# A change to a kernel

A Trainium2 kernel in raw Bass. Each change is traced through the code before it is run; then its result is given, and at the end why.

## The inputs

From the reference program:

~~~python
D_MODEL = 1024
BATCH = 1
SEQ = 2048
DEPTH = 1
GRID_W = 64
HEAD_DIM = 64
N_Q_HEADS = 8
N_KV_HEADS = 2
Q_PER_KV = N_Q_HEADS // N_KV_HEADS
ATTN_WIDTH = N_Q_HEADS * HEAD_DIM
KV_WIDTH = N_KV_HEADS * HEAD_DIM
N_FOURIER_GROUPS = 4
FOURIER_GROUP_DIM = 128
FOURIER_WIDTH = N_FOURIER_GROUPS * FOURIER_GROUP_DIM
IN_WIDTH = ATTN_WIDTH + 2 * KV_WIDTH + FOURIER_WIDTH + 2 * D_MODEL
ROPE_THETA = 10000.0
ROPE_PAIRS_PER_AXIS = HEAD_DIM // 4
Q_BLOCK = 128
D_FF = 2816
CONV_WIDTH = 3
NORM_EPS = 1e-6
kernel_name = "hybrid_gqa_fnet_convffn_block"
_drawn_inputs = setup_inputs
def setup_inputs(seed: int = 0) -> dict:
    key = jax.random.key(seed)
    ks = jax.random.split(key, 19)
    L = DEPTH
    def nrm(k, shape, scale):
        return jax.random.normal(k, shape, jnp.float32) * scale
    return {
        "x": nrm(ks[0], (BATCH, SEQ, D_MODEL), 1.0),
        "c": nrm(ks[1], (BATCH, D_MODEL), 1.0),
        "w_ada": nrm(ks[2], (L, D_MODEL, 6 * D_MODEL), 0.5 * D_MODEL ** -0.5),
        "b_ada": nrm(ks[3], (L, 6 * D_MODEL), 0.01),
        "mix_pre_g": 1.0 + nrm(ks[4], (L, D_MODEL), 0.02),
        "w_in": nrm(ks[5], (L, D_MODEL, IN_WIDTH), D_MODEL ** -0.5),
        "q_norm_g": 1.0 + nrm(ks[6], (L, HEAD_DIM), 0.02),
        "k_norm_g": 1.0 + nrm(ks[7], (L, HEAD_DIM), 0.02),
        "b_gate": nrm(ks[8], (L, 2 * D_MODEL), 0.01),
        "w_attn_branch": nrm(ks[9], (L, ATTN_WIDTH, D_MODEL), ATTN_WIDTH ** -0.5),
        "w_fourier_branch": nrm(ks[10], (L, FOURIER_WIDTH, D_MODEL), FOURIER_WIDTH ** -0.5),
        "w_out": nrm(ks[11], (L, D_MODEL, D_MODEL), D_MODEL ** -0.5),
        "mix_post_g": 1.0 + nrm(ks[12], (L, D_MODEL), 0.02),
        "ffn_pre_g": 1.0 + nrm(ks[13], (L, D_MODEL), 0.02),
        "w_up": nrm(ks[14], (L, D_MODEL, 2 * D_FF), D_MODEL ** -0.5),
        "conv_w": nrm(ks[15], (L, CONV_WIDTH, 2 * D_FF), CONV_WIDTH ** -0.5),
        "conv_b": nrm(ks[16], (L, 2 * D_FF), 0.01),
        "w_down": nrm(ks[17], (L, D_FF, D_MODEL), D_FF ** -0.5),
        "ffn_post_g": 1.0 + nrm(ks[18], (L, D_MODEL), 0.02),
    }
def setup_inputs(seed=0):
    import zlib
    import numpy as np
    out = dict(_drawn_inputs(seed))
    spreads = {}
    factors = {'b_ada': 3.787,
     'mix_pre_g': 8.0,
     'q_norm_g': 8.0,
     'k_norm_g': 8.0,
     'b_gate': 38.752,
     'mix_post_g': 8.0,
     'ffn_pre_g': 19.392,
     'conv_b': 40.302,
     'ffn_post_g': 33.136}
    for name, (base, spread) in spreads.items():
        noise = np.random.default_rng([zlib.crc32(name.encode()), seed]).standard_normal(out[name].shape)
        drawn = base * np.exp(spread * noise) if base else spread * noise
        out[name] = __import__('jax').numpy.asarray(drawn.astype(out[name].dtype))
    for name, factor in factors.items():
        out[name] = (out[name] * factor).astype(out[name].dtype)
    return out
~~~

## The kernel

This version passes the check below. Parts that the changes do not touch are left out, as marked.

~~~python
import math
from contextlib import ExitStack
import numpy as np
import concourse.bass as bass
from concourse import mybir
F32 = mybir.dt.float32
F32R = mybir.dt.float32r
ALU = mybir.AluOpType
ACT = mybir.ActivationFunctionType
AX = mybir.AxisListType
P = 128
D = 1024
S = 2048
# ... lines 14 to 16 left out
NB = S // BLK
HD = 64
NH = 8
NQC = NH * HD // P
NKV = 2
NG = 4
# ... lines 23 to 29 left out
K1 = N1 // 2 + 1
# ... lines 31 to 41 left out
    def sem(self, name):
        handle = self.ctx.enter_context(self.nc.semaphore(f"{self.tag}_{name}"))
        self.sem_nums.append(handle.num)
        return handle
# ... lines 46 to 58 left out
            def _(sp):
                sp.dma_start(ident[:], ident_d).then_inc(loaded, 16)
                sp.wait_ge(loaded, 16)
            @block.vector
            def _(dve):
                dve.memset(ones[:], 1.0)
        return loaded.num
class Ada:
    KINDS = ("shift", "scale", "gate")
    def __init__(self, r, slots, parts, c_act, w_ada, b_cols, b_ada, pre_g, post_g, ones, mod, gate_rows):
# ... lines 69 to 74 left out
        self.gains = r.sb("ada_gains", [P, 2, KD])
# ... lines 76 to 84 left out
    def load_small(self, sp):
        sp.dma_start(self.bias[:], self.b_cols).then_inc(self.s_small, 16)
        sp.dma_start(self.gains[:], self.pre_g).then_inc(self.s_small, 16)
    def load(self, sp, i, first=0, last=KD):
# ... lines 89 to 94 left out
    def load_row(self, sp, i):
        part = self.parts[i]
        before = self.gates.index(part)
        if before:
            sp.wait_ge(self.s_out, 16 * before)
        sp.dma_start(self.brow[:], self.b_ada[:, part * D:(part + 1) * D].broadcast_to([P, D])).then_inc(self.s_row, 16)
        j = part // 3
# ... lines 102 to 117 left out
    def over_partitions(self, pe, i):
        pe.wait_ge(self.s_acc, KD * (i + 1))
        acc = self.acc[:, i % 2, :]
        if self.parts[i] % 3 == 2:
            if self.gates.index(self.parts[i]):
# ... lines 123 to 131 left out
    def finish(self, dve, i):
        part = self.parts[i]
        j, kind = part // 3, self.KINDS[part % 3]
        dve.wait_ge(self.s_sum, i + 1)
        if kind == "gate":
            dve.wait_ge(self.s_row, 32 * (self.gates.index(part) + 1))
# ... lines 138 to 142 left out
        dst = self.mod[:, 2 * j + 1, :] if kind == "shift" else self.col[:]
        dve.tensor_tensor(dst, self.ps_col[:, KD * i:KD * (i + 1)], self.bias[:, part * KD:(part + 1) * KD], ALU.add)\
            .then_inc(self.s_fin, 1)
        if kind == "scale":
            dve.wait_ge(self.s_fin, 2 * i + 1)
            dve.scalar_tensor_tensor(self.mod[:, 2 * j, :], self.col[:], 1.0, self.gains[:, j, :], ALU.add, ALU.mult)\
# ... lines 149 to 151 left out
def norm_phase(nc, tag, x_d, nblocks, ident, scale, shift, hT_hi, hT_lo, make_ada=None, c_d=None, c_act=None,
# ... lines 153 to 156 left out
    with Res(nc, tag) as r:
# ... lines 158 to 165 left out
        if make_ada:
            s_c, s_silu = r.sem("c_loaded"), r.sem("silu")
# ... lines 168 to 174 left out
        def low_part(engine, n, done):
            b, k = divmod(n, KD)
            cols = slice(b * BLK, (b + 1) * BLK)
            engine.wait_ge(s_hi, n + 1)
            engine.tensor_tensor(hT_lo[:, k, cols], full[:, n % RING, :], hT_hi[:, k, cols], ALU.subtract).then_inc(done, 1)
        with r.block() as block:
            @block.sync
            def _(sp):
                def load_x(b):
                    if b >= 2:
                        sp.wait_ge(s_tr, (b - 1) * KD)
                    for j in range(TB):
                        sp.dma_start(x[b % 2][:, j, :], x_d[b * TB + j]).then_inc(s_x[b % 2][j], 16)
                if make_ada:
                    sp.dma_start(c_raw[:], c_d).then_inc(s_c, 16)
                    ada.load(sp, 0, 0, 4)
                    load_x(0)
                    ada.load(sp, 0, 4)
                    ada.load_small(sp)
                    ada.load(sp, 1)
                else:
                    load_x(0)
                if wu:
                    for j in range(2):
                        wu.load(sp, 0, j)
                for b in range(1, nblocks):
                    load_x(b)
            @block.scalar
            def _(act):
# ... lines 204 to 212 left out
                if make_ada:
                    act.wait_ge(s_c, 16)
# ... lines 215 to 264 left out
            def _(pool):
                for n in range(nblocks * KD):
                    if n % KD not in ON_DVE:
                        low_part(pool, n, s_lo_pool)
            @block.tensor
            def _(pe):
                if make_ada:
                    ada.over_partitions(pe, 0)
                for b in range(nblocks):
                    pe.wait_ge(s_xn, (b + 1) * TB)
                    for k in range(KD):
                        n = b * KD + k
                        if make_ada and n == RING:
                            ada.over_partitions(pe, 1)
                        if n >= RING:
                            pe.wait_ge(s_full, n - RING + 1)
                        for j in range(TB):
                            m = pe.transpose(ps[:, n % RING, j * P:(j + 1) * P], x[b % 2][:, j, k * P:(k + 1) * P], ident[:])
                        m.then_inc(s_tr, 1)
def f_phase(nc, w_f, hT_hi, hT_lo, f_d, make_ada):
    with Res(nc, "fin") as r:
# ... lines 286 to 296 left out
        with r.block() as block:
            @block.sync
            def _(sp):
                for k in range(KD):
                    if k >= WS:
                        sp.wait_ge(s_lo, k - WS + 1)
                    sp.dma_start(w_st[:, k % WS, :], w_f[k]).then_inc(s_w[k % WS], 16)
                ada.load_small(sp)
                for i in range(4):
                    ada.load(sp, i)
                    if ada.parts[i] in ada.gates:
                        ada.load_row(sp, i)
                        ada.store_row(sp, i)
                sp.wait_ge(ada.s_out, 32)
                for i in range(4):
                    sp.wait_ge(s_out[i], 16 * NT // 4)
            @block.vector
            def _(dve):
                for k in range(KD):
                    dve.wait_ge(s_w[k % WS], 16 * (k // WS + 1))
                    dve.tensor_copy(w_hi[:, k, :], w_st[:, k % WS, :]).then_inc(s_hi, 1)
                    dve.wait_ge(s_hi, k + 1)
                    dve.tensor_tensor(w_lo[:, k, :], w_st[:, k % WS, :], w_hi[:, k, :], ALU.subtract).then_inc(s_lo, 1)
                for i in range(4):
                    ada.accumulate(dve, i)
                    ada.finish(dve, i)
            @block.scalar
            def _(act):
                for t in range(NT):
                    act.wait_ge(s_mm, t + 1)
                    if t >= 4:
                        act.wait_ge(s_out[t % 4], 16 * (t // 4))
                    act.activation(out[:, t % 4, :], ps[:, t % 4, :], ACT.Copy).then_inc(s_ev, 1)
                    act.wait_ge(s_ev, t + 1)
                    act.dma_start(f_d[t], out[:, t % 4, :]).then_inc(s_out[t % 4], 16)
            @block.tensor
            def _(pe):
                for t in range(NT):
                    if t in ADA_AT:
                        ada.over_partitions(pe, ADA_AT.index(t))
                    if t >= 4:
                        pe.wait_ge(s_ev, t - 3)
                    for k in range(KD):
                        if t == 0:
                            pe.wait_ge(s_lo, k + 1)
                        cols = slice(t * P, (t + 1) * P)
                        m = product3(pe, ps[:, t % 4, :], hT_hi[:, k, cols], hT_lo[:, k, cols],
                                     w_hi[:, k, :], w_lo[:, k, :], k == 0, k == KD - 1)
                    m.then_inc(s_mm, 1)
def proj_phase(nc, w_z, hT_hi, hT_lo, b_gate, qk_g, rope_cos, rope_sin, swap_d, head_mean_d, ident, f_d, qkv_d, gates_d,
               z_d, kv_d):
    NQKV = NQC + 2
    C1, C2, C3 = (math.cos(2 * math.pi * n / N1) for n in (1, 2, 3))
# ... lines 350 to 353 left out
    with Res(nc, "proj") as r:
# ... lines 355 to 359 left out
        cos, sin = side[:, 0, :], side[:, 1, :]
        bg = r.sb("bg", [P, 2 * KD])
        gains = r.sb("gains", [P, NQC + 1])
        v_st = r.sb("v_st", [P, BLK])
        swap, head_mean = v_st[:, 0:P], v_st[:, P:2 * P]
# ... lines 365 to 368 left out
        z, eo, z_hi, z_lo = (side[:, a, :].rearrange("p (n c) -> p n c", n=N1) for a in range(4))
        z_hi, z_lo = z_hi.bitcast(F32R), z_lo.bitcast(F32R)
        k_st = r.sb("k_st", [P, NKV, BLK])
        kv = r.sb("kv", [P, NKV, 2, BLK], F32R)
# ... lines 373 to 375 left out
        s_c, s_eps, s_bcol = r.sem("consts"), r.sem("eps_written"), r.sem("bias_at_hand")
        s_w = [r.sem(f"w_loaded{i}") for i in range(2)]
        s_hi, s_lo, s_mm, s_zg, s_ms, s_std, s_rot, s_out, s_rope = (
            r.sem(n) for n in ("w_hi_made", "w_lo_made", "products", "zg_sq", "mean_swap", "root", "rotated", "v_or_gate", "rope"))
        s_f, s_dft, s_z, s_zst = (r.sem(n) for n in ("f_loaded", "dft_steps", "z_split", "z_stored"))
        s_k, s_v, s_tr, s_kv, s_kvst = (r.sem(n) for n in ("k_loaded", "v_loaded", "v_turned", "kv_steps", "kv_stored"))
        s_st = [r.pool_dma_sem(f"stored{n}") for n in range(NB)]
# ... lines 383 to 395 stand in the diff
                        sp.wait_ge(s_lo, 2 * i + u + 1)
                        load(2 * i + u + 2, u)
                def load_f(g):
                    src = f_d.rearrange("t p c -> p t c")[:, :, bass.ds(g * P, P)]
                    sp.dma_start(z, src).then_inc(s_f, 16)
                def load_kv(g):
                    cols = bass.ds(g * BLK, BLK)
                    sp.dma_start(v_st[:], qkv_d[NQC + 1][:, cols]).then_inc(s_v, 16)
                    for a in range(NKV):
                        for half in range(2):
                            sp.dma_start(k_st[half * HD:(half + 1) * HD, a, :],
                                         qkv_d[NQC, a * HD:(a + 1) * HD][:, cols]).then_inc(s_k, 16)
                def store_kv(g):
                    sp.wait_ge(s_kv, KVS * (g + 1))
                    for a in range(NKV):
                        sp.dma_start(kv_d[a][:, :, bass.ds(g * BLK, BLK)], kv[:, a].bitcast(F32)).then_inc(s_kvst, 16)
# ... lines 412 to 416 left out
                def body(g, first, last):
                    for j in range(PER):
# ... lines 419 to 424 left out
                        if j == 2:
                            sp.wait_ge(s_z, 2 * (g + 1))
                            for part, src in enumerate((z_hi, z_lo)):
                                at = z_d[part, bass.ds(g, 1)].rearrange("o p c -> (o p) c")
                                sp.dma_start(at, side[:, 2 + part, :]).then_inc(s_zst, 16)
# ... lines 430 to 437 left out
                sp.wait_ge(s_kvst, 16 * NKV * NG)
            @block.gpsimd
            def _(pool):
                with pool.Fori(0, NQC + 1) as c:
                    for n in range(NB):
                        pool.wait_ge(s_rot, 4 * c + n + 1)
                        pool.dma_start(qkv_d[bass.ds(c, 1), :, n * BLK:(n + 1) * BLK], out[:, n, :]).then_inc(s_st[n], 16)
                for n in range(NB):
                    pool.wait_ge(s_out, n + 1)
                    pool.dma_start(qkv_d[NQC + 1, :, n * BLK:(n + 1) * BLK], out[:, n, :]).then_inc(s_st[n], 16)
                with pool.Fori(0, 2 * KD) as g:
                    for n in range(NB):
                        pool.wait_ge(s_out, 4 * g + 4 + n + 1)
                        pool.dma_start(gates_d[n, bass.ds(g, 1), :, :], out[:, n, :]).then_inc(s_st[n], 16)
                for n in range(NB):
                    pool.wait_ge(s_st[n], 16 * NC)
            @block.scalar
            def _(act):
# ... lines 456 to 464 left out
                act.wait_ge(s_c, 16 * 6)
                act.wait_ge(s_eps, 1)
                for c in range(NQC + 1):
# ... lines 468 to 470 left out
                    for n in range(NB):
# ... lines 472 to 474 left out
                        act.activation(zg[:, n % 2, :], ps[:, n, :], ACT.Copy, scale=gains[:, c:c + 1])
# ... lines 476 to 489 left out
                with act.Fori(0, KD - 1) as i:
                    for u in range(2):
                        next_hi(2 * i + NQKV + u, i + NQKV // 2, u)
                        act.activation(bcol[:, u:u + 1], bg[:, bass.ds(2 * i + u, 1)], ACT.Copy).then_inc(s_bcol, 1)
# ... lines 494 to 496 left out
                chunk_out(NC - 2, ACT.Sigmoid, bias=bg[:, 2 * KD - 2:2 * KD - 1])
                chunk_out(NC - 1, ACT.Sigmoid, bias=bg[:, 2 * KD - 1:2 * KD])
            @block.vector
            def _(dve):
# ... lines 501 to 505 left out
                dve.wait_ge(s_c, 16 * 6)
                for c in range(NQC + 1):
                    lo_part(c + 1, (c + 1) % 2)
                    for n in range(NB):
# ... lines 510 to 515 left out
                        dve.tensor_tensor(rc, ps_sw[:, n % 2, :], sin[:, cols], ALU.mult).then_inc(s_rope, 1)
                        dve.tensor_tensor(zc, zc, cos[:, cols], ALU.mult).then_inc(s_rope, 1)
# ... lines 518 to 538 left out
                (p1, q1), (p2, q2), (p3, q3) = pq[1:]
# ... lines 540 to 573 left out
                def dft_odd_im():
                    axpy(u, C2, q2, o(4))
                    axpy(v, C2, q2, o(4), ALU.subtract)
# ... lines 577 to 586 left out
                def split_z(first):
                    if not first:
                        dve.wait_ge(s_zst, 32 * group)
                    dve.tensor_copy(z_hi, z).then_inc(s_z, 1)
                    dve.wait_ge(s_z, 2 * group + 1)
                    dve.tensor_tensor(z_lo, z, z_hi, ALU.subtract).then_inc(s_z, 1)
                def split_kv(g, first):
                    src = ps_sw[:, 0, :].rearrange("p (t a d) -> p a t d", a=NKV, d=HD)
                    dve.wait_ge(s_tr, g + 1)
                    dve.wait_ge(s_k, 64 * (g + 1))
                    if not first:
                        dve.wait_ge(s_kvst, 16 * NKV * g)
                    for a in range(NKV):
                        at = kv[:, a, 1, :].rearrange("p (t c) -> p t c", c=P)
                        dve.tensor_copy(at[:, :, 0:HD], src[:, a]).then_inc(s_kv, 1)
                        dve.tensor_copy(kv[:, a, 0, :], k_st[:, a, :]).then_inc(s_kv, 1)
                        dve.wait_ge(s_kv, KVS * g + 4 * a + 2)
                        dve.tensor_tensor(at[:, :, HD:P], src[:, a], at[:, :, 0:HD], ALU.subtract).then_inc(s_kv, 1)
                        dve.tensor_tensor(kv[HD:P, a, 0, :], k_st[HD:P, a, :], kv[HD:P, a, 0, :], ALU.subtract)\
                            .then_inc(s_kv, 1)
                def quarter(g, first):
                    nonlocal group, n
                    group, n = g, 0
                    for j, work in enumerate((dft_even, dft_odd_re, dft_odd_im, lambda: split_kv(g, first))):
# ... lines 611 to 619 left out
            @block.tensor
            def _(pe):
                def block_products(n, u):
                    for k in range(KD):
                        m = product3(pe, ps[:, n, :], w_hi[u][:, k, :], w_lo[u][:, k, :],
                                     hT_hi[:, k, n * BLK:(n + 1) * BLK], hT_lo[:, k, n * BLK:(n + 1) * BLK],
# ... lines 626 to 637 stand in the diff
                        if c:
                            pe.wait_ge(s_zg, 4 * (c - 1) + n + 1)
                        if c <= NQC and n >= 2:
                            rope_products(c, n - 2)
                        if c and n < 2:
                            rope_products(c - 1, n + 2)
# ... lines 644 to 666 left out
def fourier_phase(nc, head0, z_d, t_pos, t_chan, qkv_d, kv_d, ident, yT_d):
    with Res(nc, "fft") as r:
        z_hi, z_lo = (r.sb(n, [P, 2, N1, P], F32R) for n in ("z_hi", "z_lo"))
        tp_st = r.sb("tp_st", [P, K1, 3 * P])
        tp_hi, tp_lo = (r.sb(n, [P, K1, 3 * P], F32R) for n in ("tp_hi", "tp_lo"))
        tc_st = r.sb("tc_st", [P, 3 * P])
        tc_hi, tc_lo = (r.sb(n, [P, 3 * P], F32R) for n in ("tc_hi", "tc_lo"))
        g_hi, g_lo = (r.sb(n, [P, 2, 2, K1, P], F32R) for n in ("g_hi", "g_lo"))
        yT = r.sb("yT", [P, 2, S])
# ... lines 676 to 682 stand in the diff
            r.sem(n) for n in ("tc_loaded", "table_steps", "g", "g_hi_made", "g_lo_made", "y", "y_copied"))
        NBK = (K1 + 1) // 2
        PIECES = [(0, 3, False), (3, 3, False), (6, 3, False), (1, 4, True), (5, 3, True)]
        NY = len(PIECES)
        steps = [("G", 0, k) for k in range(K1)]
        for g in range(1, NG):
# ... lines 689 to 694 stand in the diff
        def width(b):
            return min(2, K1 - 2 * b)
        with r.block() as block:
            @block.sync
            def _(sp):
# ... lines 700 to 708 stand in the diff
                for k in range(0, K1, 3):
                    sp.dma_start(tp_st[:, k:k + 3, :], t_pos[:, k:k + 3, :]).then_inc(s_tp[k // 3], 16)
                    if k == 0:
                        load_z(0)
                load_q(sp, head0, qkv_d, 0)
                sp.dma_start(head0.kmax[:, 0, :].bitcast(F32), kv_d[0, :, 0, :]).then_inc(head0.s_km, 16)
                sp.dma_start(tc_st[:], t_chan).then_inc(s_tc, 16)
                load_z(1)
                sp.dma_start(head0.kmax[:, 1, :].bitcast(F32), kv_d[1, :, 0, :]).then_inc(head0.s_km, 16)
                load_kv(sp, head0, head0.kv, 0, kv_d, 0)
                sp.wait_ge(head0.s_q2, NB)
                load_q(sp, head0, qkv_d, 1)
                for g in range(NG):
                    if g + 2 < NG:
                        load_z(g + 2)
                    store_y(g)
                place_row(sp, head0, 0, head0.q2, 0)
                for i in range(2):
                    sp.wait_ge(s_out[i], 16 * NG // 2)
            @block.scalar
            def _(act):
                def high_part(g, b):
                    act.wait_ge(s_g, NBK * g + b + 1)
                    if g >= 2:
                        act.wait_ge(s_y, NY * (g - 1))
                    m = width(b)
                    act.activation(g_hi[:, g % 2, :, 2 * b:2 * b + m, :].rearrange("p c k m -> p k c m"),
                                   ps_g[:, (NBK * g + b) % 2, 0:m * 2 * P].rearrange("p (k c m) -> p k c m", k=m, c=2),
                                   ACT.Copy).then_inc(s_ghi, 1)
                def copy_y(g, j):
                    kk, m, mirrored = PIECES[j]
                    at = yT[:, g % 2, :].rearrange("p (k2 k1) -> p k1 k2", k1=N1)
                    act.wait_ge(s_y, NY * g + j + 1)
                    if g >= 2:
                        act.wait_ge(s_out[g % 2], 16 * (g // 2))
                    src = ps_y[:, (NY * g + j) % 4, 0:m * P].rearrange("p (k m) -> p k m", k=m)
                    dst = at[:, kk:kk + m, :]
                    if mirrored:
                        dst = at[:, N1 - kk - m + 1:N1 - kk + 1, :][:, ::-1, ::-1]
                    act.activation(dst, src, ACT.Copy).then_inc(s_yev, 1)
                for kind, g, i in steps:
                    if kind == "Y":
# ... lines 751 to 756 stand in the diff
                    dve.tensor_copy(hi, src).then_inc(s_tabs, 1)
                    dve.wait_ge(s_tabs, 2 * n + 1)
                    dve.tensor_tensor(lo, src, hi, ALU.subtract).then_inc(s_tabs, 1)
                def split_q(piece):
                    cols = slice(piece * BLK, (piece + 1) * BLK)
                    dve.tensor_copy(head0.q1[:, cols], head0.q_st[:, cols]).then_inc(head0.s_q1, 1)
                    dve.wait_ge(head0.s_q1, piece + 1)
                    dve.tensor_tensor(head0.q2[0:HD, cols], head0.q_st[0:HD, cols], head0.q1[0:HD, cols], ALU.subtract)\
                        .then_inc(head0.s_q2, 1)
# ... lines 766 to 770 left out
                                      ps_g[:, c % 2, 0:m * 2 * P].rearrange("p (k c m) -> p k c m", k=m, c=2),
                                      g_hi[:, g % 2, :, 2 * b:2 * b + m, :].rearrange("p c k m -> p k c m"),
                                      ALU.subtract).then_inc(s_glo, 1)
                def read_max(m):
                    dve.wait_ge(head0.s_m, m + 1)
                    dve.tensor_reduce(head0.mx[:, m:m + 1], ps_m[:, m % 2, :], AX.X, ALU.max).then_inc(head0.s_mr, 1)
# ... lines 777 to 787 stand in the diff
                        read_max(m)
# ... lines 789 to 796 stand in the diff
                dve.wait_ge(head0.s_mt, 1)
                dve.tensor_scalar(head0.mrow[:], ps_m[0:NT, 0, 0:P], -1.0, None, ALU.mult).then_inc(head0.s_mc, 1)
            @block.tensor
# ... lines 800 to 807 stand in the diff
                        pe.wait_ge(s_tabs, 2 * k + 2)
                    at = ps_g[:, c % 2, (k % 2) * 2 * P:(k % 2 + 1) * 2 * P]
                    imag = 0 < k < K1 - 1
                    q = product3(pe, at, z_hi[:, g % 2, k, :], z_lo[:, g % 2, k, :], tp_hi[:, k, P:3 * P],
                                 tp_lo[:, k, P:3 * P], True, not imag)
                    if imag:
                        q = product3(pe, at, z_hi[:, g % 2, 8 + k, :], z_lo[:, g % 2, 8 + k, :], tp_hi[:, k, 0:2 * P],
                                     tp_lo[:, k, 0:2 * P], False, True)
                    if k % 2 or k == K1 - 1:
                        q.then_inc(s_g, 1)
                def y_products(g, j):
# ... lines 819 to 822 left out
                    if n == 0:
                        pe.wait_ge(s_tabs, 2 * K1 + 2)
                    if n >= 4:
                        pe.wait_ge(s_yev, n - 3)
                    sine = slice(2 * P, 3 * P) if mirrored else slice(P, 2 * P)
                    at = ps_y[:, n % 4, 0:m * P]
                    product3(pe, at, tc_hi[:, 0:P], tc_lo[:, 0:P], g_hi[:, g % 2, 0, kk:kk + m, :],
                             g_lo[:, g % 2, 0, kk:kk + m, :], True, False)
                    product3(pe, at, tc_hi[:, sine], tc_lo[:, sine], g_hi[:, g % 2, 1, kk:kk + m, :],
                             g_lo[:, g % 2, 1, kk:kk + m, :], False, True).then_inc(s_y, 1)
                def max_scores(m):
                    tile, quarter = divmod(m, NB)
                    if m == 0:
                        pe.wait_ge(head0.s_km, 16)
                    if quarter == 0 and tile % (NT // NB) == 0:
                        pe.wait_ge(head0.s_q1, tile // (NT // NB) + 1)
                    if m >= 2:
                        pe.wait_ge(head0.s_mr, m - 1)
                    pe.matmul(ps_m[:, m % 2, :], head0.q1[:, tile * P:(tile + 1) * P],
                              head0.kmax[:, 0, quarter * BLK:(quarter + 1) * BLK], start=True, stop=True)\
                        .then_inc(head0.s_m, 1)
                for n, (kind, g, i) in enumerate(steps):
                    (g_products if kind == "G" else y_products)(g, i)
                    for m in maxima[n]:
                        max_scores(m)
                pe.wait_ge(head0.s_m2, 1)
                pe.transpose(ps_m[0:NT, 0, 0:P], head0.mx2[:], ident[:]).then_inc(head0.s_mt, 1)
                pe.wait_ge(head0.s_km, 16 * NKV)
class Head0:
    def __init__(self, r):
        self.kv = r.sb("kv", [P, 3, S], F32R)
        self.kmax = r.sb("kmax", [P, NKV, S], F32R)
        self.q_st = r.sb("q_st", [P, S])
        self.q1, self.q2 = r.sb("q1", [P, S], F32R), r.sb("q2", [P, S], F32R)
        self.mx, self.mx2, self.mrow = r.sb("mx", [P, NM]), r.sb("mx2", [P, NT]), r.sb("mrow", [NT, P], F32R)
        self.s_q, self.s_km, self.s_zero = r.sem("q_loaded"), r.sem("kmax_loaded"), r.sem("constant_rows")
        self.s_kv = [r.sem(f"kv_loaded{i}") for i in range(2)]
        self.s_row = [r.sem(f"row_placed{i}") for i in range(2)]
        self.s_q1, self.s_q2 = r.sem("q1_made"), r.sem("q2_made")
        self.s_m, self.s_mr, self.s_m2 = r.sem("max_scores"), r.sem("max_read"), r.sem("max_of_row")
        self.s_mt, self.s_mc = r.sem("max_turned"), r.sem("max_row")
def load_q(sp, head0, qkv_d, h):
    for half in range(2):
        src = qkv_d[h // 2, (h % 2) * HD:(h % 2 + 1) * HD, :]
        sp.dma_start(head0.q_st[half * HD:(half + 1) * HD, :], src).then_inc(head0.s_q, 16)
def load_kv(sp, head0, slot, u, kv_d, g):
    sp.dma_start(slot[:, 0:2, :].bitcast(F32), kv_d[g]).then_inc(head0.s_kv[u], 16)
    sp.dma_start(slot[0:HD, 2, :].bitcast(F32), kv_d[g, 0:HD, 0, :]).then_inc(head0.s_kv[u], 16)
# ... lines 871 to 882 stand in the diff
    ST = NB * KP
    LAG = 4
    LO_LAG = 2
    FIRST, LAST = 1, 27
    subs = [[] for _ in range(ST)]
    for m in range(NM):
        subs[FIRST + m * (LAST + 1 - FIRST) // NM].append(m)
    SPLIT = [0, 5, 11, 17]
    SCALE = HD ** -0.5
    with Res(nc, "att") as r:
        kmax, q_st, mx, mx2, mrow = head0.kmax, head0.q_st, head0.mx, head0.mx2, head0.mrow
        kv = [head0.kv, r.sb("kv1", [P, 3, S], F32R)]
        q1 = [head0.q1, r.sb("q1_1", [P, S], F32R)]
        q2 = [head0.q2, r.sb("q2_1", [P, S], F32R)]
# ... lines 897 to 907 left out
        s_q, s_kv, s_zero, s_q1, s_q2 = head0.s_q, head0.s_kv, head0.s_zero, head0.s_q1, head0.s_q2
# ... lines 909 to 914 left out
        def wait_low(engine, h, s):
# ... lines 916 to 918 left out
            if kp == KP - 1:
                engine.wait_ge(s_lo_pool, NB * h + qb + 1)
            else:
                engine.wait_ge(s_lo, KA * (NB * h + qb) + kp + 1)
        with r.block() as block:
            @block.sync
            def _(sp):
                def store(h, qb, first=False):
                    sp.wait_ge(s_oc, NB * h + qb + 1)
                    at = o_d[:, bass.ds(h, 1), :, qb * BLK:(qb + 1) * BLK]
                    for half in range(2):
                        sp.dma_start(at[half:half + 1].rearrange("a h d q -> (a h d) q"),
                                     o_sb[half * HD:(half + 1) * HD, qb % 2, :]).then_inc(s_st[qb % 2], 16)
# ... lines 932 to 934 left out
                def body(h, u, is_first, has_next):
                    if has_next:
                        if not is_first:
                            sp.wait_ge(s_pv, ST * h)
                        load_kv(sp, head0, kv[1 - u], 1 - u, kv_d, (h + 1) * NKV // NH)
# ... lines 940 to 946 left out
                    if has_next:
                        place_row(sp, head0, h + 1, q2[1 - u], 1 - u)
# ... lines 949 to 955 left out
            def _(act):
# ... lines 957 to 983 left out
                def split_q_hi(h, u, piece):
                    cols = slice(piece * BLK, (piece + 1) * BLK)
                    if piece == 0:
                        act.wait_ge(s_q, 32 * (h + 1))
# ... lines 988 to 990 left out
                def body(h, u, first_head=False, has_next=True):
                    for s in range(ST):
                        if has_next and s in SPLIT:
                            split_q_hi(h + 1, 1 - u, SPLIT.index(s))
# ... lines 995 to 1014 left out
            def _(pool):
                def body(h, first_head):
                    for qb in range(NB):
                        for kp in range(1, KA):
                            s = qb * KP + kp
                            n = KA * (NB * h + qb)
                            pool.wait_ge(s_exp, ST * h + s + 1)
                            if kp == 1:
                                if not (first_head and qb < 2):
                                    pool.wait_ge(s_sum, NB * h + qb - 1)
                                pool.tensor_tensor(acc[:, qb % 2, :], prob[:, (s - 1) % 8, :], prob[:, s % 8, :],
                                                   ALU.add).then_inc(s_add, 1)
                            else:
                                pool.wait_ge(s_add, n + kp - 1)
                                pool.tensor_tensor(acc[:, qb % 2, :], acc[:, qb % 2, :], prob[:, s % 8, :],
                                                   ALU.add).then_inc(s_add, 1)
                        pool.wait_ge(s_add, n + KA - 1)
                        pool.tensor_tensor(acc[:, qb % 2, 0:BLK], acc[:, qb % 2, 0:BLK], acc[:, qb % 2, BLK:2 * BLK],
                                           ALU.add).then_inc(s_add, 1)
                        s = qb * KP + KP - 1
                        pool.wait_ge(s_hi, ST * h + s + 1)
                        pool.tensor_tensor(prob_lo[:, s % 4, :], prob[:, s % 8, :], prob_hi[:, s % 4, :], ALU.subtract)\
                            .then_inc(s_lo_pool, 1)
                body(0, True)
                with pool.Fori(1, NH) as h:
                    body(h, False)
            @block.vector
            def _(dve):
                def split_q_lo(h, u, piece):
                    cols = slice(piece * BLK, (piece + 1) * BLK)
                    dve.wait_ge(s_q1, NB * h + piece + 1)
                    dve.tensor_tensor(q2[u][0:HD, cols], q_st[0:HD, cols], q1[u][0:HD, cols], ALU.subtract)\
# ... lines 1047 to 1063 left out
                def body(h, u, first_head, has_next):
                    for s in range(ST):
                        if has_next and s == 0:
                            dve.wait_ge(s_q, 32 * (h + 2))
# ... lines 1068 to 1076 left out
                        if has_next:
                            if s in SPLIT:
                                split_q_lo(h + 1, 1 - u, SPLIT.index(s))
# ... lines 1080 to 1085 left out
                constant_rows(dve, head0, kv[1], q2[1], 1)
# ... lines 1087 to 1097 left out
            def _(pe):
                def scores(h, u, s):
# ... lines 1100 to 1104 left out
                    for j in range(2):
                        keys = slice((2 * kp + j) * P, (2 * kp + j + 1) * P)
                        at = ps_s[:, s % 2, j * BLK:(j + 1) * BLK]
                        pe.matmul(at, kv[u][:, 0, keys], q1[u][:, cols], start=True, stop=False)
                        m = pe.matmul(at, kv[u][:, 2, keys], q2[u][:, cols], start=False, stop=True)
                    m.then_inc(s_s, 1)
                def maxima(h, u, m, g):
# ... lines 1112 to 1115 left out
                    pe.matmul(ps_m[:, m % 2, :], q1[u][:, tile * P:(tile + 1) * P],
                              kmax[:, g, quarter * BLK:(quarter + 1) * BLK], start=True, stop=True).then_inc(s_m, 1)
# ... lines 1118 to 1121 left out
                def pv(h, u, s):
# ... lines 1123 to 1128 left out
                    for j in range(2):
                        t = 2 * kp + j
                        v = kv[u][:, 1, t * P:(t + 1) * P]
                        for part, src in enumerate((prob_hi, prob_lo)):
                            m = pe.matmul(ps_o[:], v, src[:, s % 4, j * BLK:(j + 1) * BLK],
                                          start=t == 0 and part == 0, stop=t == NT - 1 and part == 1)
                    m.then_inc(s_pv, 1)
                def row_sum(h, qb, s):
# ... lines 1137 to 1145 left out
                    for j in range(2):
                        for part, src in enumerate((prob_hi, prob_lo)):
                            m = pe.matmul(ps_r[:], ones_r[:], src[:, s % 4, j * BLK:(j + 1) * BLK], start=False,
                                          stop=j == 1 and part == 1)
                    m.then_inc(s_sum, 1)
                def body(i, u, has_next, first_head=False):
# ... lines 1152 to 1155 left out
                    g = ((h + 1) * NKV // NH) if isinstance(h, int) else bass.ds((h + 1) // (NH // NKV), 1)
# ... lines 1157 to 1180 left out
def merge_phase(nc, x_d, w_branch, w_out_d, o_d, sums_d, rec_d, yT_d, gates_d, gate_rows, x1_d, first_sem, kept):
# ... lines 1182 to 1184 left out
    with Res(nc, "merge") as r:
# ... lines 1186 to 1212 left out
        with r.block() as block:
            @block.sync
            def _(sp):
                def load_w(src, i, u, first):
                    if not first:
                        sp.wait_ge(s_wlo, 2 * i + u - 1)
                    sp.dma_start(w_st[:, u, :], src).then_inc(s_w[u], 16)
# ... lines 1220 to 1223 left out
                def load_o(b, second=st_b):
# ... lines 1225 to 1227 left out
                    for half, dst in ((0, st_a), (1, second)):
                        for t in range(2):
                            src = o_d[half].rearrange("(c t) d s -> t d c s", t=2)[t][:, :, cols]
                            sp.dma_start(dst[t * HD:(t + 1) * HD, :, :], src).then_inc(s_o, 16)
                def load_rec(b, dst):
                    for t in range(2):
                        src = rec_d.rearrange("(c t) s -> t c s", t=2)[t:t + 1, :, bass.ds(b * BLK, BLK)]
                        sp.dma_start(dst[t * HD:(t + 1) * HD, :, :], src.broadcast_to([HD, KB, BLK])).then_inc(s_rb, 16)
# ... lines 1236 to 1285 left out
            def _(pool):
                with pool.Fori(0, NB) as b:
                    for j in range(TB):
                        pool.wait_ge(s_x1, TB * b + j + 1)
                        pool.dma_start(x1_d[bass.ds(TB * b + j, 1), :, :].rearrange("o p d -> (o p) d"), x1[:, j % 2, :])\
                            .then_inc(s_st[j % 2], 16)
                for i in range(2):
                    pool.wait_ge(s_st[i], 16 * NT // 2)
            @block.scalar
            def _(act):
                def hi_part(dst, i, u):
                    act.wait_ge(s_w[u], 16 * i + 16)
                    act.activation(dst, w_st[:, u, :], ACT.Copy).then_inc(s_whi, 1)
# ... lines 1299 to 1326 left out
            def _(dve):
                def branch_lo(b, m):
                    piece = KD * b + m
                    dve.wait_ge(s_whi, piece + 1)
# ... lines 1331 to 1346 left out
                def split_acts(b, part):
                    n = AS * b
                    if part == 1:
# ... lines 1350 to 1357 left out
                    if part == 2:
# ... lines 1359 to 1529 left out
            def _(pool):
                pool.memset(y[:], 0.0).then_inc(s_init, 1)
                pool.memset(u[:, :, 0:2], 0.0).then_inc(s_init, 1)
                pool.memset(u[:, :, HALF + 2:HALF + 3], 0.0).then_inc(s_init, 1)
                def kept_columns(p, v):
                    if half == 0:
                        pool.wait_ge(s_glo, p + 1)
                    elif not isinstance(p, int):
                        pool.wait_ge(s_dn, tiles * (p - 1))
                    for kept, whole in ((gc_hi, g_hi), (gc_lo, g_lo)):
                        kept = kept[:, bass.ds(p, 1), :].rearrange("p o c -> p (o c)")
                        if half == 0:
                            m = pool.tensor_copy(kept, whole[:, v, HALF:HALF + G0])
                        else:
                            m = pool.tensor_copy(whole[:, v, 0:G0], kept)
                    m.then_inc(s_gc, 1)
                kept_columns(0, 0)
                kept_columns(1, 1)
                with pool.Fori(1, NP // 2) as i:
                    for v in range(2):
                        kept_columns(2 * i + v, v)
                for t in range(tiles):
                    pool.wait_ge(s_n, t + 1)
                    pool.wait_ge(s_x[t % 3], 16 * (t // 3 + 1))
                    pool.tensor_tensor(y[:, t, :], y[:, t, :], x1[t % 3], ALU.add).then_inc(s_o, 1)
# ... lines 1555 to 1701 left out
def program(nc, x, c, w_ada, b_cols, b_ada, pre_g, post_g, w_f, w_z, b_gate, qk_g, w_branch, w_out, w_up, conv, w_dn,
            t_pos, t_chan, rope_cos, rope_sin, swap, head_mean, ident_d, out, scratch_kind="Internal"):
# ... lines 1704 to 1710 left out
    z_d = scratch("z", [2, NG, P, N1 * P])
    kv_d = scratch("kv", [NKV, P, 2, S])
    o_d = scratch("o", [2, NH, HD, S])
# ... lines 1714 to 1716 left out
    with Res(nc, "keep") as keep:
# ... lines 1718 to 1724 left out
        with Res(nc, "h1") as h1:
# ... lines 1726 to 1729 left out
            kept = proj_phase(nc, w_z, h_hi, h_lo, b_gate, qk_g, rope_cos, rope_sin, swap, head_mean, ident, f_d,
                              qkv_d, gates_d, z_d, kv_d)
        with Res(nc, "head0") as shared:
            head0 = Head0(shared)
            fourier_phase(nc, head0, z_d, t_pos, t_chan, qkv_d, kv_d, ident, yT_d)
            attention_phase(nc, head0, qkv_d, kv_d, ident, ones, o_d, sums_d)
# ... lines 1736 to 1746 left out
def tables():
    n2, k2 = np.arange(P)[:, None], np.arange(P)[None, :]
    pos = np.empty((K1, P, 3, P))
    for k1 in range(K1):
        a = 2 * np.pi * ((n2 * (k1 + N1 * k2)) % S) / S
        pos[k1, :, 0], pos[k1, :, 1], pos[k1, :, 2] = np.sin(a), np.cos(a), -np.sin(a)
    a = 2 * np.pi * ((n2 * k2) % P) / P
    chan = np.stack([np.cos(a), np.sin(a), -np.sin(a)], 1) / math.sqrt(S * P)
    grid_w, pairs = 64, HD // 4
# ... lines 1756 to 1760 left out
    swap = np.zeros((P, P))
    swap[np.arange(P) ^ 1, np.arange(P)] = 1.0
    head_mean = np.kron(np.eye(2), np.full((HD, HD), 1.0 / HD))
    made = {"t_pos": pos.transpose(1, 0, 2, 3).reshape(P, K1, 3 * P), "t_chan": chan.reshape(P, 3 * P), "rope_cos": np.cos(ang),
            "rope_sin": sign * np.sin(ang), "swap": swap, "head_mean": head_mean, "ident_d": np.eye(P)}
    return {k: np.ascontiguousarray(v.astype(np.float32)) for k, v in made.items()}
def layouts(a):
    w_in = a["w_in"][0].reshape(KD, P, -1)
    o1 = NH * HD
    o3 = o1 + 2 * NKV * HD
# ... lines 1771 to 1778 left out
    bga, bgf = by_channel(a["b_gate"][0, :D]), by_channel(a["b_gate"][0, D:])
# ... lines 1780 to 1785 left out
    laid = {
# ... lines 1787 to 1795 left out
        "b_gate": np.stack([bga, bgf], 2).reshape(P, 2 * KD),
        "qk_g": np.stack([q_g] * NQC + [k_g], 1),
# ... lines 1798 to 1815 left out
~~~

## The check

Each version is built for the chip and then run in the instruction-level simulator with its race detector on. The run must end, and the outputs must be finite and agree with the reference within bounds. A version can fail by a data race, a semaphore race, a deadlock, NaN or inf, wrong values, a read of memory that it has not written, or a refusal by the build. The simulator fills memory that was never written with NaN and refuses most reads of bytes that still belong to an earlier tile. The race detector takes semaphore waits and drains, with what follows from them, as order. Queue order serves between TensorE's matmuls and transposes, except in the row-tile case below; on another engine it does not order a compute instruction's write after an earlier compute instruction's read, whatever the distance. It also counts as data races, when nothing orders them, two engines on one PSUM bank and 32-partition quadrant, reads included; two matmuls from different row tiles of one tiling mode into one bank and quadrant; and two Pool instructions in which different Q7 cores both read or both write the same 16 partitions, the cores being counted from each operand's start partition. A wait on an engine's compute instruction covers its earlier compute instructions. Most reads of SBUF or PSUM bytes last written under another tensor's name are refused, padding included.

## Change 1, to the kernel above

~~~diff
--- before.py
+++ after.py
@@ -383,13 +383,13 @@
         with r.block() as block:
             @block.sync
             def _(sp):
-                for dst, src in ((cos, rope_cos), (sin, rope_sin), (bg[:], b_gate), (gains[:], qk_g), (swap, swap_d),
-                                 (head_mean, head_mean_d)):
-                    sp.dma_start(dst, src).then_inc(s_c, 16)
                 def load(c, u):
                     sp.dma_start(w_st[:, u:u + 1, :, :],
                                  w_z[bass.ds(c, 1), :, :].rearrange("o p (k m) -> p o k m", k=KD)).then_inc(s_w[u], 16)
                 load(0, 0)
+                for dst, src in ((cos, rope_cos), (sin, rope_sin), (bg[:], b_gate), (gains[:], qk_g), (swap, swap_d),
+                                 (head_mean, head_mean_d)):
+                    sp.dma_start(dst, src).then_inc(s_c, 16)
                 load(1, 1)
                 with sp.Fori(0, NQKV // 2) as i:
                     for u in range(2):
@@ -626,12 +626,13 @@
                                      k == 0, k == KD - 1)
                     m.then_inc(s_mm, 1)
                 def rope_products(c, n):
+                    if c == 0 and n == 0:
+                        pe.wait_ge(s_c, 16 * 6)
                     pe.wait_ge(s_zg, 4 * c + n + 1)
                     if c or n >= 2:
                         pe.wait_ge(s_rot, 4 * c + n - 1)
                     pe.matmul(ps_sw[:, n % 2, :], swap, zg[:, n % 2, :], start=True, stop=True)
                     pe.matmul(ps_ms[:, n % 2, :], head_mean, sq[:, n % 2, :], start=True, stop=True).then_inc(s_ms, 1)
-                pe.wait_ge(s_c, 16 * 6)
                 for c in range(NQC + 2):
                     pe.wait_ge(s_lo, c + 1)
                     for n in range(NB):
@@ -676,7 +677,7 @@
         ps_g = r.ps("ps_g", [P, 2, BLK])
         ps_y = r.ps("ps_y", [P, 4, BLK])
         ps_m = r.ps("ps_m", [P, 2, BLK])
-        s_z = [r.sem(f"z_loaded{i}") for i in range(2)]
+        s_z = [[r.sem(f"z_loaded{i}_{a}") for a in range(2)] for i in range(2)]
         s_out = [r.sem(f"y_stored{i}") for i in range(2)]
         s_tp = [r.sem(f"tp_loaded{i}") for i in range(K1 // 3)]
         s_tc, s_tabs, s_g, s_ghi, s_glo, s_y, s_yev = (
@@ -689,6 +690,7 @@
             steps += [("G", g, k) for k in range(K1)] + [("Y", g - 1, j) for j in range(NY)]
         steps += [("Y", NG - 1, j) for j in range(NY)]
         FIRST = 6
+        SPLIT = [4, 8, 14, 20]
         maxima = [[] for _ in steps]
         for m in range(NM):
             maxima[FIRST + m * (len(steps) - 2 - FIRST) // NM].append(m)
@@ -700,9 +702,11 @@
                 def load_z(g):
                     if g >= 2:
                         sp.wait_ge(s_g, NBK * (g - 1))
-                    for part, dst in enumerate((z_hi, z_lo)):
-                        sp.dma_start(dst[:, g % 2, :, :].rearrange("p n c -> p (n c)").bitcast(F32), z_d[part, g])\
-                            .then_inc(s_z[g % 2], 16)
+                    for a in range(2):
+                        for part, dst in enumerate((z_hi, z_lo)):
+                            halves = lambda z: z.rearrange("p (b a n) -> p a b n", a=2, b=2)[:, a]
+                            sp.dma_start(halves(dst[:, g % 2, :, :].rearrange("p n c -> p (n c)").bitcast(F32)),
+                                         halves(z_d[part, g])).then_inc(s_z[g % 2][a], 16)
                 def store_y(g):
                     sp.wait_ge(s_yev, NY * (g + 1))
                     sp.dma_start(yT_d[g], yT[:, g % 2, :]).then_inc(s_out[g % 2], 16)
@@ -751,6 +755,9 @@
                         copy_y(g, i)
                     elif i % 2 or i == K1 - 1:
                         high_part(g, i // 2)
+            @block.gpsimd
+            def _(pool):
+                constant_rows(pool, head0, head0.kv, head0.q2, 0)
             @block.vector
             def _(dve):
                 def split_table(n, hi, lo, src):
@@ -777,11 +784,6 @@
                 for k in range(K1):
                     dve.wait_ge(s_tp[k // 3], 16)
                     split_table(k, tp_hi[:, k, :], tp_lo[:, k, :], tp_st[:, k, :])
-                dve.wait_ge(head0.s_q, 32)
-                for piece in range(NB):
-                    split_q(piece)
-                dve.wait_ge(s_tc, 16)
-                split_table(K1, tc_hi[:], tc_lo[:], tc_st[:])
                 behind = None
                 for n, (kind, g, i) in enumerate(steps):
                     for m in maxima[n]:
@@ -789,8 +791,13 @@
                     if behind is not None:
                         low_part(*behind)
                     behind = (g, i // 2) if kind == "G" and (i % 2 or i == K1 - 1) else None
-                    if n == FIRST:
-                        constant_rows(dve, head0, head0.kv, head0.q2, 0)
+                    if n in SPLIT:
+                        if n == SPLIT[0]:
+                            dve.wait_ge(head0.s_q, 32)
+                        split_q(SPLIT.index(n))
+                    if n == K1:
+                        dve.wait_ge(s_tc, 16)
+                        split_table(K1, tc_hi[:], tc_lo[:], tc_st[:])
                 dve.wait_ge(head0.s_mr, NM)
                 dve.tensor_reduce(head0.mx2[:], head0.mx[:].rearrange("p (t a) -> p t a", a=NB), AX.X, ALU.max)\
                     .then_inc(head0.s_m2, 1)
@@ -800,8 +807,8 @@
             def _(pe):
                 def g_products(g, k):
                     c = NBK * g + k // 2
-                    if k == 0:
-                        pe.wait_ge(s_z[g % 2], 32 * (g // 2 + 1))
+                    if k % 4 == 0:
+                        pe.wait_ge(s_z[g % 2][min(k // 4, 1)], 32 * (g // 2 + 1))
                     if k % 2 == 0 and c >= 2:
                         pe.wait_ge(s_glo, c - 1)
                     if g == 0:
@@ -871,12 +878,12 @@
 def place_row(sp, head0, h, q2, u):
     sp.wait_ge(head0.s_mc, h + 1)
     sp.dma_start(q2[HD:HD + 1, :].bitcast(F32), head0.mrow[:].bitcast(F32)).then_inc(head0.s_row[u], 16)
-def constant_rows(dve, head0, kv, q2, u):
-    dve.memset(q2[HD:P, :].bitcast(F32), 0.0).then_inc(head0.s_zero, 1)
-    dve.memset(kv[HD:P, 2, :].bitcast(F32), 0.0).then_inc(head0.s_zero, 1)
-    dve.wait_ge(head0.s_zero, 3 * u + 2)
-    dve.memset(kv[HD:HD + 1, 2, :].bitcast(F32), 1.0).then_inc(head0.s_zero, 1)
-    dve.wait_ge(head0.s_zero, 3 * u + 3)
+def constant_rows(engine, head0, kv, q2, u):
+    engine.memset(q2[HD:P, :].bitcast(F32), 0.0).then_inc(head0.s_zero, 1)
+    engine.memset(kv[HD:P, 2, :].bitcast(F32), 0.0).then_inc(head0.s_zero, 1)
+    engine.wait_ge(head0.s_zero, 3 * u + 2)
+    engine.memset(kv[HD:HD + 1, 2, :].bitcast(F32), 1.0).then_inc(head0.s_zero, 1)
+    engine.wait_ge(head0.s_zero, 3 * u + 3)
 def attention_phase(nc, head0, qkv_d, kv_d, ident, ones, o_d, sums_d):
     KP = NT // 2
     KA = KP - 1
~~~

### Trace

1. The hunks in order.
 - proj sync: `load(0, 0)` (w_st slot 0, s_w[0]) now precedes the six constant loads (s_c).
 - proj PE: the s_c wait moves into `rope_products` at c == 0, n == 0.
 - fourier: `s_z` becomes two semaphores per z slot.
 - fourier: `SPLIT = [4, 8, 14, 20]` is added.
 - `load_z`: four DMAs per g, each carrying a half.
 - fourier: a new gpsimd block runs `constant_rows` on head0.kv and head0.q2 (s_zero).
 - DVE: the four `split_q` calls and the t_chan split leave the front. They go into the step loop, and `constant_rows` leaves DVE.
 - `g_products`: waits at k % 4 == 0.
 - `constant_rows`: its parameter becomes a generic engine.

2. Proj constants. Does PE read swap or head_mean before they land? The loop calls `rope_products(c, n - 2)` for n >= 2, so the first call is (0, 0), at c = 0, n = 2. It waits `s_c` for 96, the full total of six DMAs. Every later swap or head_mean matmul follows it on PE. Block products read only w_hi, w_lo, hT_hi and hT_lo, under s_lo. ACT and DVE keep their own `wait_ge(s_c, 16 * 6)`. `load(0, 0)` fills w_st, which no constant shares: the constants live in side, bg, gains and v_st. This closes.

3. Halves of z. N1 = 16 and K1 = 9. The row of 2048 columns splits as (b=2, a=2, n=512), which is four slots per piece. For a = 0 the slots are 0-3 and 8-11. For a = 1 they are 4-7 and 12-15. Both sides of the DMA use the same view, and partitions remain dim 0. `g_products` reads slot k and, for k = 1..7, slot 8 + k.
 - k = 0..3 reads 0-3 and 9-11, after s_z[..][0].
 - k = 4..7 reads 4-7 and 12-15, after s_z[..][1].
 - k = 8 reads slot 8, from a = 0, already awaited at k = 0. Its own wait takes min(2, 1) = 1, which is also loaded.

4. Counts on s_z. Each (slot, a) gets hi and lo, so 32 per g. For g = 0 and 1 the wait is for 32, for g = 2 and 3 it is for 64. Can a g = 2 increment meet the g = 0 wait? `load_z(2)` first waits `s_g >= NBK * 1` = 5, reached after all G products of g = 0, which came after both s_z waits. It also protects the slot's old data. For g = 3 the wait is s_g >= 10. Every wait names a total of all DMAs issued so far on its semaphore, as the Trainium skill on DMA asks, where only the full increment shows that the data has landed.

5. Moved DVE splits: deadlock? There are 4 * 9 + 4 * 5 = 56 steps. Maxima m goes to step 6 + m * 48 // 64.
 - Piece 0 is needed by m = 0, at step 6, and is made at 4.
 - Piece 1 is needed by m = 16, at step 18, and is made at 8.
 - Piece 2 is needed at step 30 and made at 14.
 - Piece 3 is needed at step 42 and made at 20.

 `read_max` at a DVE step precedes the split there, but no piece is needed at its own split step. PE's run-ahead stops at s_glo and s_mr, and DVE's next items do not need PE beyond those steps. The `s_q` wait for 32 at step 4 depends on `load_q`, issued on sync with no wait before it.

6. The t_chan split at n == K1 = 9: s_tabs stands at 18, the wait inside is for 2 * 9 + 1 = 19, and it ends at 20. Y products wait for 2 * K1 + 2 = 20 and begin at step 18 with Y 0. Sync issues tc_st before anything that blocks. Sync then waits `s_q2 >= NB` = 4, met at DVE step 20, and issues `load_z(2)` afterwards. G 2 starts at step 23, so DVE reaches 20 without it. Steps 9 to 17 use z slot 1, loaded before the s_q2 wait. No cycle appears.

7. q_st reuse: `load_q(sp, head0, qkv_d, 1)` overwrites q_st after s_q2 = 4. That count follows each piece's s_q1 wait and the subtraction, so all q_st reads are covered.

8. `constant_rows` on Pool, legality. These are SBUF fp32 memsets over partitions 64-127 and over 64 alone, with no PSUM. The two kv memsets start at partition 64, so the same core handles the overlap, and `engine.wait_ge(head0.s_zero, 3 * u + 2)` = 2 stands between them. Three increments leave s_zero at 3. The attention call on DVE with u = 1 waits for 5 and 6, the continued counts.

9. Who else writes those bytes within the fourier phase?
 - `load_kv` writes kv[:, 0:2, :] and kv[0:HD, 2, :], disjoint from kv[HD:P, 2, :].
 - `split_q` writes q2[0:HD], disjoint from q2[HD:P].
 - `place_row(sp, head0, 0, head0.q2, 0)` writes `q2[HD:HD + 1, :]`, partition 64, all 2048 columns. The Pool memset `q2[HD:P, :]` writes the same bytes.

10. Is that pair ordered? `place_row` begins `sp.wait_ge(head0.s_mc, h + 1)`, for 1. The increment comes from DVE's `tensor_scalar(head0.mrow[:], ...)`. In the earlier version the memsets ran on DVE before that instruction, so waiting on s_mc covered them. They now sit on Pool and signal only s_zero. The chain behind s_mc is DVE after s_mt from PE, after s_m2 from DVE, after s_mr, s_m, s_q1, s_km and s_q. No link is a Pool increment.

11. Could sync pick up Pool otherwise? Its waits in this phase are s_g in `load_z`, s_q2, s_yev in `store_y`, s_mc, and s_out at the end. ACT's printed waits are s_g, s_y, s_out. PE's are s_z, s_glo, s_tabs, s_yev, s_km, s_q1, s_mr, s_m2. The only s_zero waits printed for this phase are Pool's own. A few lines of low_part and of the start of y_products are left out, but nothing printed joins Pool to the others. Attention's waits on s_zero come in a later phase, after the DMA was issued.

12. Consequence: the memset of 0.0 and the row DMA are two writes to q2 partition 64 with no order between them. In time the memset runs near the phase start and the DMA near its end, so values would probably be right. A detector that takes only semaphores and drains as order still finds the pair.

13. Weighing. The proj move, z halves, split positions and counts all close, with no deadlock, unwritten read or illegal operand among them. The unordered write pair on head0.q2 row 64 does not depend on a schedule, since no wait links Pool to sync. The forecast is a data race between Pool's memset of `q2[HD:P, :]` and the DMA in `place_row`.

Verdict before the run: it fails with a data race (chance of passing: 7 in 100).

### Result

The version failed with a semaphore race.

~~~text
SemaphoreRace: PE (I-4610) waits for semaphore $180 head0_kmax_loaded >= 16, which can be met by SP (I-4187) (incremented it to 16) and also by SP (I-4193) (incremented it to 32): on hardware the wait may pass after either.
~~~

## Trying a fix

PE waits in `max_scores` at m == 0 for `head0_kmax_loaded` >= 16. SP's first kmax DMA (I-4187) brings it to 16, its second (I-4193) to 32, with no SP wait between. Each adds 16 separate engine increments, so a mixture may meet the wait. What hid this is likely the front `dve.wait_ge(s_tc, 16)`: the tc_st DMA follows the first kmax DMA, and PE's s_glo waits stood behind it before m = 0 at step 6. The change moved it to n == K1 = 9. SP has to order the second DMA after the counted increments; one wait there keeps all counts, where a second semaphore would touch more lines. Step 10's unordered pair on q2 partition 64 also remains, so SP waits for s_zero = 3 before `place_row`. The other printed waits hold: s_q and s_z name totals, with later loads gated by s_q2 and s_g.

~~~diff
--- before.py
+++ after.py
@@ -719,4 +719,5 @@
                 sp.dma_start(tc_st[:], t_chan).then_inc(s_tc, 16)
                 load_z(1)
+                sp.wait_ge(head0.s_km, 16)
                 sp.dma_start(head0.kmax[:, 1, :].bitcast(F32), kv_d[1, :, 0, :]).then_inc(head0.s_km, 16)
                 load_kv(sp, head0, head0.kv, 0, kv_d, 0)
@@ -727,4 +728,5 @@
                         load_z(g + 2)
                     store_y(g)
+                sp.wait_ge(head0.s_zero, 3)
                 place_row(sp, head0, 0, head0.q2, 0)
                 for i in range(2):
~~~

The second kmax DMA starts only after all 16 counted increments, so it cannot help meet the wait for 16; the last PE wait for 32 still sees both. The first DMA depends on no engine, so no deadlock arises. Pool makes three s_zero increments unconditionally, and sync's wait for 3 covers both writes to row 64. The main risk is another order that the early s_tc and s_q waits supplied, or a left-out use of s_zero. Chance of passing: 86 in 100.

The patched version passed the check.

The run confirms that the semaphore race is gone and that nothing else fails; the patched version was not run on a chip. It cures the fault but orders more than needed: the second kmax load and the queued `load_kv` wait for the first kmax load. Issuing that load after `sp.wait_ge(head0.s_q2, NB)` would also follow PE's wait. The forecast's "both writes to row 64" is wrong: one Pool memset writes that row of `head0.q2`. The `s_zero` hunk was not tested alone.

## Why change 1 failed

The deciding rule: where earlier waits have not already shown the waiter that the counted DMA increments have landed, an increment that a wait did not count is safe only when it is ordered after the wait, or after the increments that the wait counted. The Trainium skill's DMA page gives the chip's side: increments of two DMAs in flight can fill 16 before the first has landed, so PE could read stale `kmax`. The protection before the change, likely the early `s_tc` wait carried to PE by `s_glo`, is inferred. That page denies completion order per issuing engine in general, so the chain is no rule to build on for a chip (not run).

The trace in hindsight. No step tested `s_km`. Step 10 lists it as a mere link ("after s_mr, s_m, s_q1, s_km and s_q"), and step 4 applied the full-increment rule to `s_z` alone. Steps 5 and 6 followed the moved splits for deadlock and for their own data, but never asked what the early `dve.wait_ge(head0.s_q, 32)` and `dve.wait_ge(s_tc, 16)` had ordered for PE through `s_glo`. Step 13's claim that the counts "all close" does not hold for `s_km`.

The pair forecast in steps 9 to 12, Pool's memset of `q2[HD:P, :]` against `place_row`, is unordered in the printed code. The failing run stopped on another fault, so no run reports it. The patched version does not have it: `sp.wait_ge(head0.s_zero, 3)` stands before `place_row`. The verdict of failure was right, but the forecast named another kind of race, because the fault at PE step 6 was not seen.

To carry over. When waits move later on one engine, list what they ordered for other engines through its signals, and recheck every semaphore that two in-flight DMAs share while a wait names only the first one's count.
